# A change to a kernel

A Trainium2 kernel in raw Bass. Each change is traced through the code before it is run; then its result is given, and at the end why.

## The inputs

From the reference program:

~~~python
D_MODEL = 2048
BATCH = 1
SEQ = 256
DEPTH = 1
HEAD_DIM = 128
D_MIX = D_MODEL
N_MIX_HEADS = D_MIX // HEAD_DIM
RET_HEADS = N_MIX_HEADS // 4
GDN_HEADS = (N_MIX_HEADS - RET_HEADS) // 2
MOBA_HEADS = N_MIX_HEADS - RET_HEADS - GDN_HEADS
RET_W = RET_HEADS * HEAD_DIM
GDN_W = GDN_HEADS * HEAD_DIM
MOBA_W = MOBA_HEADS * HEAD_DIM
IN_WIDTH = 4 * RET_W + 4 * GDN_W + 2 * GDN_HEADS + 4 * MOBA_W
RET_CHUNK = 128
GDN_CHUNK = 64
GDN_CONV = 4
MOBA_BLOCK = 256
MOBA_TOP_K = 3
MOBA_Q_BLOCK = 64
RMS_EPS = 1e-6
kernel_name = 'hymba_style_retention_gdn_moba_block'
_drawn_inputs = setup_inputs
def setup_inputs(seed: int = 0) -> dict:
    key = jax.random.key(seed)
    ks = jax.random.split(key, 12)
    f32 = jnp.float32
    x = jax.random.normal(ks[0], (BATCH, SEQ, D_MODEL), f32)
    norm_w = 1.0 + 0.02 * jax.random.normal(ks[1], (DEPTH, D_MODEL), f32)
    w_in = jax.random.normal(ks[2], (DEPTH, D_MODEL, IN_WIDTH), f32) * D_MODEL ** -0.5
    conv_w = jax.random.normal(ks[3], (DEPTH, GDN_CONV, 3 * GDN_W), f32) * GDN_CONV ** -0.5
    a_log = jnp.log(jax.random.uniform(ks[4], (DEPTH, GDN_HEADS), f32, minval=1.0, maxval=16.0))
    dt = jnp.exp(jax.random.uniform(ks[5], (DEPTH, GDN_HEADS), f32,
                                    minval=math.log(1e-3), maxval=math.log(0.1)))
    dt_bias = dt + jnp.log(-jnp.expm1(-dt))
    ret_norm_w = 1.0 + 0.02 * jax.random.normal(ks[6], (DEPTH, RET_HEADS, HEAD_DIM), f32)
    gdn_norm_w = 1.0 + 0.02 * jax.random.normal(ks[7], (DEPTH, HEAD_DIM), f32)
    q_norm_w = 1.0 + 0.02 * jax.random.normal(ks[8], (DEPTH, HEAD_DIM), f32)
    k_norm_w = 1.0 + 0.02 * jax.random.normal(ks[9], (DEPTH, HEAD_DIM), f32)
    w_out = jax.random.normal(ks[10], (DEPTH, D_MIX, D_MODEL), f32) * D_MIX ** -0.5
    return {'x': x, 'norm_w': norm_w, 'w_in': w_in, 'conv_w': conv_w, 'a_log': a_log,
            'dt_bias': dt_bias, 'ret_norm_w': ret_norm_w, 'gdn_norm_w': gdn_norm_w,
            'q_norm_w': q_norm_w, 'k_norm_w': k_norm_w, 'w_out': w_out}
def setup_inputs(seed=0):
    import zlib
    import numpy as np
    out = dict(_drawn_inputs(seed))
    spreads = {}
    factors = {'norm_w': 3.392, 'ret_norm_w': 8.0, 'gdn_norm_w': 8.0, 'q_norm_w': 8.0, 'k_norm_w': 8.0}
    for name, (base, spread) in spreads.items():
        noise = np.random.default_rng([zlib.crc32(name.encode()), seed]).standard_normal(out[name].shape)
        drawn = base * np.exp(spread * noise) if base else spread * noise
        out[name] = jnp.asarray(drawn.astype(out[name].dtype))
    for name, factor in factors.items():
        out[name] = (out[name] * factor).astype(out[name].dtype)
    return out
~~~

## The kernel

This version passes the check below. Parts that the changes do not touch are left out, as marked.

~~~python
from contextlib import ExitStack
import numpy as np
import concourse.bass as bass
from concourse import mybir
F32 = mybir.dt.float32
F32R = mybir.dt.float32r
ALU = mybir.AluOpType
ACT = mybir.ActivationFunctionType
AX = mybir.AxisListType
P = 128
D = 2048
T = 256
C = T // P
KC = D // P
RET, GDN, MOBA = 4, 6, 6
RET_COL = 0
GDN_COL = 4 * RET * P
AB_COL = GDN_COL + 4 * GDN * P
MOBA_COL = AB_COL + 2 * GDN
AB = 2 * GDN
EPS = 1e-6
SCALE = float(P) ** -0.5
CONV = 4
PAD = CONV - 1
TK = 2
TPH = KC // TK
UPT = 4 * TK
HEADS = RET + GDN + MOBA
GROUPS = HEADS + D // 512
NRAW, NSPLIT, LEAD = 8, 4, 3
TILES = GROUPS * TPH
PAIRS = [("gdn", 0), ("gdn", 1), ("gdn", 2), ("ret", 0), ("ret", 1), ("moba", 0), ("moba", 1), ("moba", 2)]
Y_BLOCK = {"ret": 0, "gdn": RET, "moba": RET + GDN}
VEC_LO = (1, 3, 5, 7)
LOW_AT = 4
LEVELS = 7
HALF = P // 2
K_ID, K_UP, K_ONE = 0, P, 2 * P
K_POW = 3 * P
K_FIRST = K_POW + 8
K_LEVEL = K_FIRST
K_DECAY = K_LEVEL + (LEVELS - 1) * P
K_DIST = K_DECAY + RET * P
K_FIRST_T = K_DIST + 3 * P
K_STACK = K_FIRST_T + HALF
K_KDEC = K_STACK + HALF
K_QDEC = K_KDEC + RET
K_COLS = K_QDEC + RET
R_NORM = 0
R_CONV = R_NORM + KC
R_RET = R_CONV + CONV * 3 * GDN
R_GDN = R_RET + RET
R_Q = R_GDN + 1
R_K = R_Q + 1
R_ROWS = R_K + 1
U_GDN = {"gram": 18, "tail": 20, "vtok": 25, "t5": 77}
for _l in range(1, LEVELS):
    U_GDN[f"x{_l}"] = 29 + 8 * _l
    U_GDN[f"y{_l}"] = 33 + 8 * _l
U_GDN.update(x6=81, y6=85, v0=90, s1=95, ks=99, v1=103, o=108)
U_FIRST = 98
U_TAIL = 10
U_RET = {"gram": 18, "s1": 24, "qs": 30, "o": 30, "tr": 46}
U_MOBA = {"nrm": 8, "bc": 16, "score": 22, "pt": 40, "o": 48}
def constants():
    t = np.zeros((P, K_COLS), np.float64)
    p, c = np.arange(P)[:, None], np.arange(P)[None, :]
    t[:, K_ID:K_ID + P] = p == c
    t[:, K_UP:K_UP + P] = p <= c
    t[:, K_ONE:K_ONE + P] = 1
    for l in range(1, LEVELS):
        b = 2 ** l
        t[:, K_LEVEL + (l - 1) * P:K_LEVEL + l * P] = ((p // b) % 2 == 1) & (c // b == p // b - 1)
    for h in range(RET):
        lg = np.log1p(-2.0 ** (-5.0 - h))
        t[:, K_DECAY + h * P:K_DECAY + (h + 1) * P] = np.where(c >= p, np.exp(np.maximum(c - p, 0) * lg), 0) * SCALE
        t[:, K_KDEC + h] = np.exp((P - 1 - np.arange(P)) * lg) * SCALE
        t[:, K_QDEC + h] = np.exp((np.arange(P) + 1) * lg)
    c2 = np.arange(HALF)[None, :]
    t[:, K_FIRST_T:K_FIRST_T + HALF] = np.where((c2 % 2 == 1) & (p % HALF == c2 - 1), -1, 0)
    t[:, K_STACK:K_STACK + HALF] = p % HALF == c2
    s = np.arange(2 * P)[None, :]
    t[:, K_DIST:K_DIST + P] = np.where(c <= p, c - p, -1e30)
    t[:, K_DIST + P:K_DIST + 3 * P] = np.where(s <= p + P, s - p - P, -1e30)
    t[:, K_POW:K_POW + 8] = -0.5
    return t.astype(np.float32)
def layer(nc, x, norm_w, w_in, conv_w, a_log, dt_bias, ret_norm_w, gdn_norm_w, q_norm_w, k_norm_w, w_out,
          table, out):
    ctx = ExitStack()
    with ctx:
        def sb(name, shape, dt=F32):
            return ctx.enter_context(nc.sbuf_tensor(name, shape, dt))
        sems = {}
        def S(name):
            if name not in sems:
                sems[name] = ctx.enter_context(nc.semaphore(name))
            return sems[name]
        w_raw = sb("w_raw", [P, NRAW, TK * 512])
        w_hi = sb("w_hi", [P, NSPLIT, TK * 512], F32R)
        w_lo = sb("w_lo", [P, NSPLIT, TK * 512], F32R)
        hT = sb("hT", [P, KC, 2, T], F32R)
        yT = sb("yT", [P, KC, 2, T], F32R)
        cst = sb("cst", [P, K_COLS])
        prow = sb("prow", [R_ROWS, P])
        pcol = sb("pcol", [P, R_ROWS])
        raw = sb("raw", [P, 2, 4, PAD + T])
# ... lines 107 to 111 left out
        vT = sb("vT", [P, 2, T])
        zg = sb("zg", [P, 2, T])
        dd = sb("dd", [P, 4, P])
        ee = sb("ee", [P, 4, P])
# ... lines 116 to 137 left out
        pj = [ctx.enter_context(nc.psum_tensor(f"pj{s}", [P, 512], F32)) for s in range(4)]
        mx = [ctx.enter_context(nc.psum_tensor(f"mx{s}", [P, 512], F32)) for s in range(4)]
# ... lines 140 to 147 left out
        def h_tmp(k, n=1):
            buf = (cv, th)[k // 2 % 6 // 3]
            at = k // 2 % 3 * 512 + k % 2 * T
            return buf[:, at:at + n * T]
        def four(ap):
            return ap.rearrange("p (n c) -> p n c", c=P)
        def stacked(bank):
            return bank[:, 0:4 * HALF].rearrange("p (n c) -> p n c", n=4)
        A_G, A_BETA, A_GC, A_NGC, A_EGC, A_NEGC, A_GL, A_Z, A_E, A_U, A_L, A_T1, A_T2, A_T3, A_ELAST, A_TB = range(16)
        def chunk_in(h, s, c):
            return raw[:, h, s, PAD + c * P:PAD + (c + 1) * P]
        def lo_count(n, vec):
            v = n // TPH * len(VEC_LO) + sum(q < n % TPH for q in VEC_LO)
            return v if vec else n - v
        def wait_lo(eng, n):
            if n % TPH in VEC_LO:
                eng.wait_ge(S("lo_vec"), lo_count(n + 1, True))
            else:
                eng.wait_ge(S("lo_pool"), lo_count(n + 1, False))
        def wait_used(eng, n):
            g, q = n // TPH, n % TPH
            if q < TPH - 1:
                eng.wait_ge(S("tile_used"), (TPH - 1) * g + q + 1)
            elif g < HEADS:
                eng.wait_ge(S("proj_done"), 4 * (g + 1))
            else:
                eng.wait_ge(S("out_psum"), 2 * (g + 1 - HEADS))
        def evacuated(v):
            head, rest = divmod(v + 6, 64)
            return (head - 1, rest // 2) if 0 < head <= HEADS and rest < 8 and rest % 2 == 0 else None
        def low_part(eng, n, name):
            eng.wait_ge(S("hi_done"), n + 1)
            eng.tensor_tensor(w_lo[:, n % NSPLIT, :], w_raw[:, n % NRAW, :],
                              w_hi[:, n % NSPLIT, :].bitcast(F32), ALU.subtract).then_inc(S(name), 1)
        block = ctx.enter_context(nc.Block())
        @block.sync
        def _(sp):
# ... lines 185 to 210 left out
            def load_x(n):
                g, c = n // 2, n % 2
                if n >= 3:
                    sp.wait_ge(S("out_ready"), n - 2)
                sp.dma_start(cv[:, (n % 3) * 512:(n % 3 + 1) * 512],
                             x[0, c * P:(c + 1) * P, g * 512:(g + 1) * 512]).then_inc(S(f"xr_in{n % 3}"), 16)
            for n in range(TILES):
                load(n)
                group = n // TPH - 1 - HEADS
                if group >= 0 and n % TPH == 3:
                    load_x(2 * group)
                    load_x(2 * group + 1)
# ... lines 223 to 236 left out
        def _(act):
            act.dma_start(prow[R_NORM:R_CONV, :], norm_w[0].rearrange("(k p) -> k p", p=P)).then_inc(S("norm_in"), 16)
            def high_part(n):
                act.wait_ge(S(f"w_in{n % NRAW}"), 16 * TK * (n // NRAW + 1))
                if n >= NSPLIT:
                    wait_used(act, n - NSPLIT)
                act.activation(w_hi[:, n % NSPLIT, :], w_raw[:, n % NRAW, :], ACT.Copy).then_inc(S("hi_done"), 1)
            def evacuate_low(g, s):
                act.wait_ge(S("proj_done"), 4 * g + s + 1)
                act.activation(ev_lo[:, s, :], pj[s][:, T:2 * T], ACT.Copy).then_inc(S("ev_lo_done"), 1)
            def send(n):
                g, c = n // 2, n % 2
                act.wait_ge(S("out_ready"), n + 1)
                act.dma_start(out[0, c * P:(c + 1) * P, g * 512:(g + 1) * 512],
                              sq[:, n % 2].rearrange("p c k t -> p (c k t)")).then_inc(S(f"out_sent{n % 2}"), 16)
            pos = [0]
            def advance(u):
                for v in range(pos[0], min(u, 64 * GROUPS)):
                    if evacuated(v):
                        evacuate_low(*evacuated(v))
                    if v % UPT == 0 and v // UPT + LEAD < TILES:
                        high_part(v // UPT + LEAD)
                    if v > 64 * HEADS and v % 64 == 0:
                        send(2 * (v // 64 - HEADS) - 2)
                        send(2 * (v // 64 - HEADS) - 1)
                pos[0] = max(pos[0], u)
# ... lines 263 to 269 left out
            for k in range(KC):
# ... lines 271 to 273 left out
                if k == 1 or k == 3:
                    high_part(k // 2 + 1)
                if k % 2 and k >= 5:
                    advance(UPT * (k // 2 - 1))
            act.wait_ge(S("wab_in"), 16)
# ... lines 279 to 296 left out
            def gate_tanh(p):
                act.wait_ge(S("evac"), 8 * (p + 1))
                if p:
                    act.wait_ge(S("yf_done"), p)
                act.activation(zg[:, :, :], raw[:, :, 3, PAD:], ACT.Tanh, scale=0.5).then_inc(S("tanh_z"), 1)
            def split_y(p, y0):
                act.wait_ge(S("yf_done"), p + 1)
                act.activation(yT[:, y0:y0 + 2, 0, :], yf[:, :, :], ACT.Copy).then_inc(S("y_hi"), 1)
            def tail(p):
                if p and PAIRS[p - 1][0] == "gdn":
                    split_y(p - 1, Y_BLOCK["gdn"] + 2 * PAIRS[p - 1][1])
            def decay_exp(j):
                act.wait_ge(S("clip_done"), 4 * (j + 1))
                act.activation(ee[:, :, :], dd[:, :, :], ACT.Exp).then_inc(S("exp_decay"), 1)
            def tanh_first(j):
                act.wait_ge(S("conv_v"), 2 * j + 1)
                th3, cv3 = (b[:, :].rearrange("p (h s t) -> p h s t", h=2, s=3) for b in (th, cv))
                act.activation(th3[:, 0], cv3[:, 0], ACT.Tanh, scale=0.5).then_inc(S("tanh_kq"), 1)
            def mix_gdn(p, j, base):
                U = {k: base + v for k, v in U_GDN.items()}
# ... lines 317 to 319 left out
                act.activation(sq[:, 0], kq[:, 0], ACT.Square).then_inc(S("sq"), 1)
                act.wait_ge(S("conv_kq"), 2 * j + 2)
                act.activation(th3[:, 1, 0:2], cv3[:, 1, 0:2], ACT.Tanh, scale=0.5).then_inc(S("tanh_kq"), 1)
                act.wait_ge(S("silu_kq"), 4 * j + 4)
# ... lines 324 to 338 left out
                def widen(dst, src, wide, name):
                    for a in (0, HALF):
                        part = src[a:a + HALF, :, a:a + HALF] if wide else src[a:a + HALF, :, :]
                        act.activation(dst[a:a + HALF, :, a:a + HALF], part, ACT.Copy).then_inc(S(name), 1)
# ... lines 343 to 374 left out
            def squares(p):
                act.wait_ge(S("os_full"), p + 1)
                for n in range(4):
                    act.wait_ge(S("os_sq"), 4 * p + n) if 4 * p + n else None
                    act.activation(xs[:, 0, :], os_[:, n // 2, n % 2, :], ACT.Square,
                                   accum_out=sm[:, 48 + n:49 + n]).then_inc(S("os_sq"), 1)
            def mix_ret(p, j, base):
                U = {k: base + v for k, v in U_RET.items()}
# ... lines 383 to 389 left out
                    act.activation(ktok[:, h, :], mx[2][:, h * P:(h + 1) * P], ACT.Copy,
                                   scale=cst[:, K_KDEC + 2 * j + h:K_KDEC + 2 * j + h + 1]).then_inc(S("r_ktok"), 1)
                advance(U["s1"])
                act.wait_ge(S("r_s1_psum"), j + 1)
                act.activation(st[:, :, :], mx[3][:, 0:2 * P].rearrange("p (h c) -> p h c", h=2), ACT.Copy).then_inc(S("r_st"), 1)
                advance(U["o"])
                act.wait_ge(S("o_psum"), p + 1)
                act.activation(os_[:, :, :, :], mx[2][:, :].rearrange("p (h c e) -> p h c e", h=2, c=C), ACT.Copy).then_inc(S("os"), 1)
                squares(p)
                advance(U["tr"])
                split_y(p, Y_BLOCK["ret"] + 2 * j)
            def mix_moba(p, j, base):
                U = {k: base + v for k, v in U_MOBA.items()}
                lg = th[:, 0:6 * P].rearrange("p (h c) -> p h c", h=2)
                pr = th[:, 6 * P:12 * P].rearrange("p (h c) -> p h c", h=2)
                advance(base + 1)
                for h in range(2):
                    act.wait_ge(S("evac"), 8 * p + 4 * h + 2)
                    act.activation(sq[:, h].rearrange("p c k t -> p (c k t)").rearrange("p (s t) -> p s t", s=2),
                                   raw[:, h, 0:2, PAD:], ACT.Square).then_inc(S("m_sq"), 1)
                gate_tanh(p)
                advance(U["nrm"])
                act.wait_ge(S("m_vtok"), j + 1)
                act.activation(vr[:, :, :], four(mx[1][:, :]), ACT.Copy).then_inc(S("m_vr"), 1)
                advance(U["score"])
                act.wait_ge(S("score"), j + 1)
                for h in range(2):
                    for c in range(C):
                        a, b = (0, P) if c == 0 else (P, 3 * P)
                        act.activation(lg[:, h, a:b], mx[(0, 3)[h]][:, a:b], ACT.Copy,
                                       scale=sm[:, 64 + 4 * h + c:65 + 4 * h + c]).then_inc(S("m_lg"), 1)
                for n in range(4):
                    h, c = n // 2, n % 2
                    a, b = (0, P) if c == 0 else (P, 3 * P)
                    act.wait_ge(S("m_max"), 4 * j + n + 1)
                    act.activation(pr[:, h, a:b], lg[:, h, a:b], ACT.Exp, bias=sm[:, 72 + n:73 + n],
                                   accum_out=sm[:, 76 + n:77 + n]).then_inc(S("m_exp"), 1)
                advance(U["pt"])
                act.wait_ge(S("pt_psum"), 2 * j + 1)
                act.activation(kq[:, 0].rearrange("p c k t -> p (c k t)")[:, 0:3 * P], mx[2][:, 0:3 * P], ACT.Copy).then_inc(S("pt_a"), 1)
                advance(U["o"])
                split_y(p, Y_BLOCK["moba"] + 2 * j)
            advance(U_FIRST)
            decay_exp(0)
            tanh_first(0)
            advance(128)
            for p, (kind, j) in enumerate(PAIRS):
                {"gdn": mix_gdn, "ret": mix_ret, "moba": mix_moba}[kind](p, j, 128 * (p + 1))
                advance(128 * (p + 2))
            advance(64 * GROUPS)
            send(6)
            send(7)
            act.wait_ge(S("out_sent0"), 64)
            act.wait_ge(S("out_sent1"), 64)
        @block.gpsimd
        def _(pool):
            pos = [0]
            def advance(u):
                for v in range(pos[0], min(u, 64 * GROUPS)):
                    n = v // UPT + LEAD
                    if v % UPT == 0 and n < TILES and n % TPH not in VEC_LO:
                        low_part(pool, n, "lo_pool")
                pos[0] = max(pos[0], u)
            def power(dst, src, n):
                return pool.tensor_tensor(sm[:, dst:dst + n], sm[:, src:src + n], cst[:, K_POW:K_POW + n], ALU.pow)
            pool.memset(raw[:, :, :, 0:PAD], 0.0).then_inc(S("pad_zero"), 1)
            pool.memset(mB[:, :, :], 0.0).then_inc(S("wide_zero"), 1)
            pool.memset(gt[:, :, :], 0.0).then_inc(S("wide_zero"), 1)
            pool.wait_ge(S("cst_in"), 16)
            pool.wait_ge(S("ms_done"), 1)
            power(6, 4, 2).then_inc(S("rstd_done"), 1)
            for n in range(LEAD):
                if n not in VEC_LO:
                    low_part(pool, n, "lo_pool")
            advance(56)
            def split_y(p, y0):
                pool.wait_ge(S("y_hi"), p + 1)
                pool.tensor_tensor(yT[:, y0:y0 + 2, 1, :], yf[:, :, :], yT[:, y0:y0 + 2, 0, :].bitcast(F32),
                                   ALU.subtract).then_inc(S("y_lo"), 1)
            def tail(p):
                if p and PAIRS[p - 1][0] == "gdn":
                    split_y(p - 1, Y_BLOCK["gdn"] + 2 * PAIRS[p - 1][1])
            def rms_power(p):
                pool.wait_ge(S("o_ms"), p + 1)
                power(56, 52, 4).then_inc(S("o_pow"), 1)
            def mix_gdn(p, j, base):
                U = {k: base + v for k, v in U_GDN.items()}
                advance(base + 1)
                advance(U["gram"])
                pool.wait_ge(S("g_norm"), j + 1)
                power(32, 24, 8).then_inc(S("g_pow"), 1)
                tail(p)
                advance(U["o"])
                rms_power(p)
            def mix_ret(p, j, base):
                U = {k: base + v for k, v in U_RET.items()}
                advance(base + 1)
                tail(p)
                advance(U["o"])
                rms_power(p)
                advance(U["tr"])
                split_y(p, Y_BLOCK["ret"] + 2 * j)
            def mix_moba(p, j, base):
                U = {k: base + v for k, v in U_MOBA.items()}
                advance(U["nrm"])
                pool.wait_ge(S("m_norm"), j + 1)
                power(64, 80, 8).then_inc(S("m_pow"), 1)
                advance(U["o"])
                split_y(p, Y_BLOCK["moba"] + 2 * j)
            advance(128)
            for p, (kind, j) in enumerate(PAIRS):
                {"gdn": mix_gdn, "ret": mix_ret, "moba": mix_moba}[kind](p, j, 128 * (p + 1))
                advance(128 * (p + 2))
            advance(64 * GROUPS)
        @block.vector
        def _(dve):
            pos = [0]
            def evacuate(g, s):
                dve.wait_ge(S("ev_lo_done"), 4 * g + s + 1)
                if g == 0 and s == 0:
                    dve.wait_ge(S("pad_zero"), 1)
                dve.tensor_tensor(raw[:, g % 2, s, PAD:], pj[s][:, 0:T], ev_lo[:, s, :], ALU.add).then_inc(S("evac"), 1)
            def residual(n):
                g, c = n // 2, n % 2
                dve.wait_ge(S("out_psum"), n + 1)
                dve.wait_ge(S(f"xr_in{n % 3}"), 16 * (n // 3 + 1))
                if n >= 2:
                    dve.wait_ge(S(f"out_sent{n % 2}"), 16 * (n // 2))
                dve.tensor_tensor(sq[:, n % 2].rearrange("p c k t -> p (c k t)"), pj[n % 4][:, :],
                                  cv[:, (n % 3) * 512:(n % 3 + 1) * 512], ALU.add).then_inc(S("out_ready"), 1)
            def advance(u):
                for v in range(pos[0], min(u, 64 * GROUPS)):
                    if evacuated(v):
                        evacuate(*evacuated(v))
                    n = v // UPT + LEAD
                    if v % UPT == LOW_AT and n < TILES and n % TPH in VEC_LO:
                        low_part(dve, n, "lo_vec")
                    if v > 64 * HEADS and v % 64 == 0:
                        residual(2 * (v // 64 - HEADS) - 2)
                        residual(2 * (v // 64 - HEADS) - 1)
                pos[0] = max(pos[0], u)
            for c in range(C):
                dve.wait_ge(S(f"x{c}_in"), 16)
                if c:
                    dve.wait_ge(S("ss_vec"), c)
                dve.scalar_tensor_tensor(junk_v, x_sb[:, c, 1024:], 1.0, x_sb[:, c, 1024:], ALU.mult, ALU.mult,
                                         accum_out=sm[:, 2 * c + 1:2 * c + 2]).then_inc(S("ss_vec"), 1)
            dve.wait_ge(S("ss_vec"), C)
            dve.wait_ge(S("ss_act"), C)
            halves = sm[:, 0:4].rearrange("p (c h) -> p c h", h=2)
            dve.tensor_tensor(sm[:, 8:10], halves[:, :, 0], halves[:, :, 1], ALU.add).then_inc(S("ss2"), 1)
            dve.wait_ge(S("ss2"), 1)
            dve.tensor_scalar(sm[:, 4:6], sm[:, 8:10], 1.0 / D, EPS, ALU.mult, ALU.add).then_inc(S("ms_done"), 1)
            dve.wait_ge(S("norm_psum"), 1)
            dve.tensor_copy(pcol[:, 0:KC], mx[3][:, 0:KC]).then_inc(S("norm_cols"), 1)
            dve.wait_ge(S("rstd_psum"), 1)
            dve.tensor_copy(rstd_row, mx[3][:, 0:T]).then_inc(S("rstd_row"), 1)
            dve.wait_ge(S("rstd_row"), 1)
            def norm_two(b):
                dve.wait_ge(S("hT_psum"), b + 1)
                if b >= 6:
                    dve.wait_ge(S("h_hi"), 2 * (b - 6) + 2)
                    dve.wait_ge(S("h_lo"), 2 * (b - 6) + 2)
                dve.tensor_tensor(h_tmp(2 * b, 2).rearrange("p (k t) -> p k t", k=2),
                                  (pj + mx)[b][:, :].rearrange("p (k t) -> p k t", k=2),
                                  rstd_row.unsqueeze(1).broadcast_to([P, 2, T]), ALU.mult).then_inc(S("h_tmp"), 1)
            norm_two(0)
            norm_two(1)
            for k in range(KC):
# ... lines 559 to 561 left out
                if k < 2:
                    norm_two(k + 2)
                elif k % 2 and k // 2 + 3 < KC // 2:
                    norm_two(k // 2 + 3)
                if k == 3:
# ... lines 567 to 578 left out
            def link(ins):
                steps[0] += 1
                ins.then_inc(S("ab_step"), 1)
                dve.wait_ge(S("ab_step"), steps[0])
            def over_chunks(ap):
                return ap.unsqueeze(1).broadcast_to([P, C, GDN])
# ... lines 585 to 612 left out
            dve.tensor_tensor(sm[:, 22:23], pcol[:, R_Q:R_Q + 1], pcol[:, R_K:R_K + 1], ALU.mult).then_inc(S("wqk0"), 1)
            dve.wait_ge(S("wqk0"), 1)
            dve.tensor_scalar(sm[:, 23:24], sm[:, 22:23], SCALE, None, ALU.mult).then_inc(S("wqk"), 1)
            dve.tensor_scalar(sm[:, 96:96 + RET + 1], pcol[:, R_RET:R_GDN + 1], 0.5, None, ALU.mult).then_inc(S("halfw"), 1)
            def gate(p):
                dve.wait_ge(S("tanh_z"), p + 1)
                dve.scalar_tensor_tensor(zg[:, :, :], zg[:, :, :], 1.0, raw[:, :, 3, PAD:], ALU.add, ALU.mult).then_inc(S("zg"), 1)
            def mean_square(p, gdn):
                dve.wait_ge(S("os_sq"), 4 * p + 4)
                if gdn:
                    dve.tensor_tensor(sm[:, 104:108], sm[:, 48:52], sm[:, 112:116], ALU.mult).then_inc(S("o_ms0"), 1)
                    dve.wait_ge(S("o_ms0"), p + 1)
                    dve.tensor_scalar(sm[:, 52:56], sm[:, 104:108], EPS, None, ALU.add).then_inc(S("o_ms"), 1)
                else:
                    dve.tensor_scalar(sm[:, 52:56], sm[:, 48:52], 1.0 / P, EPS, ALU.mult, ALU.add).then_inc(S("o_ms"), 1)
            def norm_out(p, gdn):
                dve.wait_ge(S("o_pow"), p + 1)
                if gdn:
                    dve.tensor_tensor(sm[:, 60:64], sm[:, 56:60], sm[:, 108:112], ALU.mult).then_inc(S("o_fac"), 1)
                else:
                    dve.tensor_copy(sm[:, 60:64], sm[:, 56:60]).then_inc(S("o_fac"), 1)
                dve.wait_ge(S("o_fac"), p + 1)
                dve.tensor_tensor(on[:, :, :, :].rearrange("p h c e -> p (h c) e"), os_[:, :, :, :].rearrange("p h c e -> p (h c) e"),
                                  sm[:, 60:64].unsqueeze(2).broadcast_to([P, 4, P]), ALU.mult).then_inc(S("on"), 1)
            def tail(p):
                if p and PAIRS[p - 1][0] == "gdn":
                    gated_pair(p - 1, mx[2], [sm[:, 96 + RET:97 + RET]] * 2)
            def tail_norm(p):
                if p and PAIRS[p - 1][0] == "gdn":
                    norm_out(p - 1, True)
            th3, cv3 = (b[:, :].rearrange("p (h s t) -> p h s t", h=2, s=3) for b in (th, cv))
            def conv(p, j, h, s):
                dst = cv3[:, h, {0: 1, 1: 0, 2: 2}[s]]
                dve.wait_ge(S("evac"), 8 * p + 4 * h + s + 1)
                for k in range(CONV):
                    tap = pcol[:, R_CONV + k * 3 * GDN + s * GDN + 2 * j + h:][:, 0:1]
                    if k == 0:
                        ins = dve.tensor_scalar(dst, raw[:, h, s, 0:T], tap, None, ALU.mult)
                    else:
                        conv_step[0] += 1
                        ins.then_inc(S("conv_step"), 1)
                        dve.wait_ge(S("conv_step"), conv_step[0])
                        ins = dve.scalar_tensor_tensor(dst, raw[:, h, s, k:k + T], tap, dst, ALU.mult, ALU.add)
                return ins
            def conv_kq(p, j, h):
                conv(p, j, h, 1).then_inc(S("conv_one"), 1)
                conv(p, j, h, 0).then_inc(S("conv_kq"), 1)
            def silu_kq(j, h):
                dve.wait_ge(S("tanh_kq"), 2 * j + h + 1)
                for i in range(2):
                    dve.scalar_tensor_tensor(kq[:, h, :, i, :], th3[:, h, i].rearrange("p (c t) -> p c t", c=C), 1.0,
                                             cv3[:, h, i].rearrange("p (c t) -> p c t", c=C), ALU.add, ALU.mult).then_inc(S("silu_kq"), 1)
            def decay_clip(j):
                dve.wait_ge(S("gcb"), j + 1)
                for n in range(4):
                    h, c = n // 2, n % 2
                    dve.tensor_scalar(dd[:, n, :], mx[3][:, n * P:(n + 1) * P], ab[:, A_NGC, c, 2 * j + h:2 * j + h + 1], 0.0,
                                      ALU.add, ALU.min).then_inc(S("clip_done"), 1)
            def decay_mask(j):
                dve.wait_ge(S("exp_decay"), j + 1)
                dve.tensor_tensor(er[:, :, :], ee[:, :, :], upper.unsqueeze(1).broadcast_to([P, 4, P]), ALU.mult).then_inc(S("er1"), 1)
            def mix_gdn(p, j, base):
                U = {k: base + v for k, v in U_GDN.items()}
                advance(base + 1)
                conv(p, j, 1, 1).then_inc(S("conv_one"), 1)
                conv(p, j, 1, 0).then_inc(S("conv_kq"), 1)
                tail_norm(p)
                silu_kq(j, 1)
                conv(p, j, 1, 2).then_inc(S("conv_v"), 1)
                advance(base + 9)
                dve.wait_ge(S("tanh_v"), j + 1)
                dve.scalar_tensor_tensor(vT[:, :, :], th3[:, :, 2], 1.0, cv3[:, :, 2], ALU.add, ALU.mult).then_inc(S("silu_v"), 1)
                advance(U["gram"])
                dve.wait_ge(S("gram"), j + 1)
                dve.tensor_scalar(sm[:, 24:32], mx[3][:, 2 * P:2 * P + 8], 4 * EPS, None, ALU.add).then_inc(S("g_norm"), 1)
                tail(p)
                dve.wait_ge(S("g_pow"), j + 1)
                rk = sm[:, 32:40].rearrange("p (n k) -> p n k", k=2)[:, :, 0]
                rq = sm[:, 32:40].rearrange("p (n k) -> p n k", k=2)[:, :, 1]
                nk = sm[:, 24:32].rearrange("p (n k) -> p n k", k=2)[:, :, 0]
                dve.wait_ge(S("er1"), j + 1)
                dve.tensor_tensor(ee[:, :, :], er[:, :, :], rk.unsqueeze(2).broadcast_to([P, 4, P]), ALU.mult).then_inc(S("er2"), 1)
                dve.scalar_tensor_tensor(sm[:, 40:44], nk, 0.5, rk, ALU.mult, ALU.mult).then_inc(S("g_scalars"), 1)
                dve.tensor_scalar(sm[:, 108:112], rq, SCALE, None, ALU.mult).then_inc(S("g_q"), 1)
                dve.wait_ge(S("g_q"), j + 1)
                dve.scalar_tensor_tensor(sm[:, 112:116], sm[:, 108:112], 1.0 / P, sm[:, 108:112], ALU.mult, ALU.mult).then_inc(S("g_q2"), 1)
                for h in range(2):
                    dve.tensor_tensor(sm[:, 44 + 2 * h:46 + 2 * h], rk[:, 2 * h:2 * h + 2], ab[:, A_BETA, :, 2 * j + h], ALU.mult).then_inc(S("g_b"), 1)
                dve.wait_ge(S("g_b"), 2 * j + 2)
                dve.wait_ge(S("er2"), j + 1)
                for n in range(4):
                    at = (n % 2) * T
                    dve.scalar_tensor_tensor(mT[:, n, :], mx[n // 2][:, at:at + P], sm[:, 44 + n:45 + n], ee[:, n, :],
                                             ALU.mult, ALU.mult).then_inc(S("mt"), 1)
                dve.wait_ge(S("mt"), 4 * j + 4)
                for a in (0, HALF):
                    first = cst[a:a + HALF, K_FIRST_T:K_FIRST_T + HALF].unsqueeze(1).broadcast_to([HALF, 4, HALF])
                    dve.tensor_tensor(gs[a:a + HALF, :, :], mT[a:a + HALF, :, a:a + HALF], first, ALU.mult).then_inc(S("gs_pairs"), 1)
                dve.wait_ge(S("gs_pairs"), 2 * j + 2)
                stack = cst[:, K_STACK:K_STACK + HALF].unsqueeze(1).broadcast_to([P, 4, HALF])
                dve.tensor_tensor(gs[:, :, :], gs[:, :, :], stack, ALU.add).then_inc(S("gs"), 1)
                def turn(l):
                    dve.wait_ge(S("gs"), 6 * j + l + 1)
                    dve.transpose(gm[:, :, :].rearrange("p n c -> p (n c)"), gs[:, :, :].rearrange("p n c -> p (n c)")).then_inc(S("gm"), 1)
                turn(0)
                for h in range(2):
                    dve.tensor_tensor(aT[:, 2 * h:2 * h + 2, :], mx[h][:, :].rearrange("p (c k t) -> p c k t", c=C, k=2)[:, :, 1],
                                      ee[:, 2 * h:2 * h + 2, :], ALU.mult).then_inc(S("at"), 1)
                for h in range(2):
                    dve.scalar_tensor_tensor(sm[:, 116 + h:117 + h], rk[:, 2 * h:2 * h + 1], ab[:, A_ELAST, 0, 2 * j + h:2 * j + h + 1],
                                             sm[:, 44 + 2 * h:45 + 2 * h], ALU.mult, ALU.mult).then_inc(S("g_el"), 1)
                gate(p)
                for l in range(1, LEVELS):
                    advance(U[f"x{l}"])
                    dve.wait_ge(S("x_psum"), (LEVELS - 1) * j + l)
                    mask = cst[:, K_LEVEL + (l - 1) * P:K_LEVEL + l * P].rearrange("p (a c) -> p a c", a=2)
                    dve.tensor_tensor(xs[:, :, :].rearrange("p n (a c) -> p n a c", a=2),
                                      stacked(mx[0]).unsqueeze(2).broadcast_to([P, 4, 2, HALF]),
                                      mask.unsqueeze(1).broadcast_to([P, 4, 2, HALF]), ALU.mult).then_inc(S("xs"), 1)
                    advance(U[f"y{l}"])
                    dve.wait_ge(S("y_psum"), (LEVELS - 1) * j + l)
                    if l < LEVELS - 1:
                        dve.tensor_tensor(gs[:, :, :], gs[:, :, :], stacked(mx[1]), ALU.subtract).then_inc(S("gs"), 1)
                        if l < 5:
                            turn(l)
                        if j + 1 < GDN // 2:
                            if l == 1:
                                decay_clip(j + 1)
                            elif l == 2:
                                decay_mask(j + 1)
                            elif l == 5:
                                conv(p + 1, j + 1, 0, 1).then_inc(S("conv_one"), 1)
                    else:
                        dve.tensor_scalar(gt[0:HALF, :, HALF:P], stacked(mx[1])[0:HALF], -1.0, None, ALU.mult).then_inc(S("gt_done"), 1)
                        if j + 1 < GDN // 2:
                            conv(p + 1, j + 1, 0, 0).then_inc(S("conv_kq"), 1)
                advance(U["v0"])
                dve.wait_ge(S("v0_psum"), j + 1)
                dve.wait_ge(S("g_el"), 2 * j + 2)
                for h in range(2):
                    dve.tensor_scalar(v0s[:, h, :], mx[3][:, h * P:(h + 1) * P], sm[:, 116 + h:117 + h], None, ALU.mult).then_inc(S("v0s"), 1)
                advance(U["ks"])
                dve.wait_ge(S("ks_psum"), j + 1)
                dve.wait_ge(S("vr"), 4 * j + 4)
                for h in range(2):
                    dve.scalar_tensor_tensor(vr[:, 2 * h + 1, :], mx[0][:, h * P:(h + 1) * P], ab[:, A_NEGC, 1, 2 * j + h:2 * j + h + 1],
                                             vr[:, 2 * h + 1, :], ALU.mult, ALU.add).then_inc(S("vr1"), 1)
                if j + 1 < GDN // 2:
                    conv(p + 1, j + 1, 0, 2).then_inc(S("conv_v"), 1)
                advance(U["o"])
                dve.wait_ge(S("os"), p + 1)
                for h in range(2):
                    ins = dve.scalar_tensor_tensor(os_[:, h, 1, :], mx[0][:, (2 + h) * P:(3 + h) * P], ab[:, A_EGC, 1, 2 * j + h:2 * j + h + 1],
                                                   os_[:, h, 1, :], ALU.mult, ALU.add)
                ins.then_inc(S("os_full"), 1)
                if j + 1 < GDN // 2:
                    silu_kq(j + 1, 0)
                mean_square(p, True)
            def gated_pair(p, psum, weights):
                dve.wait_ge(S("otr"), p + 1)
                dve.wait_ge(S("zg"), p + 1)
                for h in range(2):
                    ins = dve.scalar_tensor_tensor(yf[:, h, :], psum[:, h * T:(h + 1) * T], weights[h], zg[:, h, :], ALU.mult, ALU.mult)
                    if h == 1:
                        ins.then_inc(S("yf_done"), 1)
            def mix_ret(p, j, base):
                U = {k: base + v for k, v in U_RET.items()}
                advance(base + 1)
                tail_norm(p)
                tail(p)
                gate(p)
                advance(U["gram"])
                dve.wait_ge(S("r_gram"), j + 1)
# ... lines 786 to 797 left out
                norm_out(p, False)
                advance(U["tr"])
                gated_pair(p, mx[0], [sm[:, 96 + 2 * j + h:97 + 2 * j + h] for h in range(2)])
            def mix_moba(p, j, base):
                U = {k: base + v for k, v in U_MOBA.items()}
                lg = th[:, 0:6 * P].rearrange("p (h c) -> p h c", h=2)
                pr = th[:, 6 * P:12 * P].rearrange("p (h c) -> p h c", h=2)
                advance(base + 1)
                gate(p)
                advance(U["nrm"])
                dve.wait_ge(S("m_nrm"), j + 1)
                dve.tensor_scalar(sm[:, 80:88], mx[3][:, 0:8], 1.0 / P, EPS, ALU.mult, ALU.add).then_inc(S("m_norm"), 1)
                advance(U["bc"])
                dve.wait_ge(S("m_bc"), j + 1)
                for h in range(2):
                    dve.scalar_tensor_tensor(vT[:, h, :], raw[:, h, 1, PAD:], sm[:, 23:24], mx[2][:, h * T:(h + 1) * T], ALU.mult, ALU.mult).then_inc(S("knT"), 1)
                advance(U["score"])
                for h in range(2):
                    head = 2 * j + h
                    slope = 2.0 ** (-8.0 * (head + 1) / MOBA)
                    dve.wait_ge(S("m_lg"), 4 * j + 2 * h + 2)
                    dve.scalar_tensor_tensor(lg[:, h, :], cst[:, K_DIST:K_DIST + 3 * P], slope, lg[:, h, :], ALU.mult, ALU.add).then_inc(S("m_alibi"), 1)
                    dve.wait_ge(S("m_alibi"), 2 * j + h + 1)
                    for c in range(C):
                        a, b = (0, P) if c == 0 else (P, 3 * P)
                        n = 2 * h + c
                        dve.tensor_reduce(sm[:, 72 + n:73 + n], lg[:, h, a:b], AX.X, ALU.max, negate=True).then_inc(S("m_max"), 1)
                for h in range(2):
                    dve.wait_ge(S("m_exp"), 4 * j + 2 * h + 2)
                    dve.reciprocal(sm[:, 88 + 2 * h:90 + 2 * h], sm[:, 76 + 2 * h:78 + 2 * h]).then_inc(S("m_rec"), 1)
                    dve.wait_ge(S("m_rec"), 2 * j + h + 1)
                    for c in range(C):
                        a, b = (0, P) if c == 0 else (P, 3 * P)
                        n = 2 * h + c
                        dve.tensor_scalar(pr[:, h, a:b], pr[:, h, a:b], sm[:, 88 + n:89 + n], None, ALU.mult).then_inc(S("m_prob"), 1)
                advance(U["pt"])
                dve.wait_ge(S("pt_psum"), 2 * j + 2)
                dve.tensor_copy(kq[:, 1].rearrange("p c k t -> p (c k t)")[:, 0:3 * P], mx[0][:, 0:3 * P]).then_inc(S("pt_v"), 1)
                advance(U["o"])
                dve.wait_ge(S("otr"), p + 1)
                dve.wait_ge(S("zg"), p + 1)
                dve.scalar_tensor_tensor(yf[:, :, :], mx[1][:, :].rearrange("p (h t) -> p h t", h=2), 0.5, zg[:, :, :],
                                         ALU.mult, ALU.mult).then_inc(S("yf_done"), 1)
            conv_step = [0]
            conv_kq(0, 0, 0)
            advance(U_FIRST)
            decay_clip(0)
            advance(U_FIRST + 4)
            conv(0, 0, 0, 2).then_inc(S("conv_v"), 1)
            decay_mask(0)
            silu_kq(0, 0)
            advance(128)
            for p, (kind, j) in enumerate(PAIRS):
                {"gdn": mix_gdn, "ret": mix_ret, "moba": mix_moba}[kind](p, j, 128 * (p + 1))
                advance(128 * (p + 2))
            advance(64 * GROUPS)
            residual(6)
            residual(7)
        @block.tensor
        def _(pe):
            pos = [0]
            def unit(v):
                g, t = v // 64, v // UPT
                n, r = t, v % UPT
                if r == 0:
                    wait_lo(pe, n)
                hi = w_hi[:, n % NSPLIT, :].rearrange("p (k c) -> p k c", k=TK)
                lo = w_lo[:, n % NSPLIT, :].rearrange("p (k c) -> p k c", k=TK)
                if g < HEADS:
                    s, k = r // TK, r % TK
                    kc = (t % TPH) * TK + k
                    first, last = kc == 0, kc == KC - 1
                    if first and g == 0:
                        pe.wait_ge(S("h_tmp"), s + 1)
                    if g == 0 and s == 0:
                        pe.wait_ge(S("h_lo"), kc + 1)
                    if first and g:
                        pe.wait_ge(S("evac"), 4 * (g - 1) + s + 1)
                    cols = slice(s * P, (s + 1) * P)
                    def low(**kw):
                        return pe.matmul(pj[s][:, 0:T], lo[:, k, cols], hT[:, kc, 0, :], **kw)
                    def high(**kw):
                        return pe.matmul(pj[s][:, :], hi[:, k, cols], hT[:, kc].rearrange("p a t -> p (a t)"), **kw)
                    if last:
                        low(start=False, stop=False)
                        ins = high(start=False, stop=True)
                        ins.then_inc(S("proj_done"), 1)
                    else:
                        high(start=first, stop=False)
                        ins = low(start=False, stop=False)
                else:
                    k, c, half = r // 4, r // 2 % 2, r % 2
                    kc = (t % TPH) * TK + k
                    first, last = kc == 0, kc == KC - 1
                    bank = pj[(2 * (g - HEADS) + c) % 4]
                    if first and half == 0:
                        if g == HEADS:
                            pe.wait_ge(S("evac"), 4 * (HEADS - 1) + c + 1)
                        elif g == HEADS + 1:
                            pe.wait_ge(S("evac"), 4 * (HEADS - 1) + c + 3)
                        elif g >= HEADS + 2:
                            pe.wait_ge(S("out_ready"), 2 * (g - HEADS - 2) + c + 1)
                    if kc % 2 == 0 and half == 0 and c == 0 and g == HEADS:
                        block_ready(kc // 2)
                    tok = slice(c * P, (c + 1) * P)
                    if half == 0:
                        ins = pe.matmul(bank[:, :], yT[:, kc, 0, tok], hi[:, k, :], start=first, stop=False)
                    else:
                        pe.matmul(bank[:, :], yT[:, kc, 1, tok], hi[:, k, :], start=False, stop=False)
                        ins = pe.matmul(bank[:, :], yT[:, kc, 0, tok], lo[:, k, :], start=False, stop=last)
                        if last:
                            ins.then_inc(S("out_psum"), 1)
                if r == UPT - 1 and not last:
                    ins.then_inc(S("tile_used"), 1)
            def block_ready(b):
                order = {"ret": 3, "gdn": 0, "moba": 5}
                kind = "ret" if b < 2 else "gdn" if b < 5 else "moba"
                p = order[kind] + b - {"ret": 0, "gdn": 2, "moba": 5}[kind]
                pe.wait_ge(S("y_lo"), p + 1)
            def stream(u):
                for v in range(pos[0], min(u, 64 * GROUPS)):
                    unit(v)
                pos[0] = max(pos[0], u)
            def x_blocks(b, c):
                for k in range(2 * b, 2 * b + 2):
                    ins = pe.transpose((pj + mx)[b][:, k % 2 * T + c * P:k % 2 * T + (c + 1) * P],
                                       x_sb[:, c, k * P:(k + 1) * P], ident)
                return ins
# ... lines 926 to 963 left out
            def decay_rows(j):
                if j:
                    pe.wait_ge(S("ktok"), j)
                for n in range(4):
                    h, c = n // 2, n % 2
                    ins = pe.matmul(mx[3][:, n * P:(n + 1) * P], ab[:, A_GC, c, 2 * j + h:2 * j + h + 1].broadcast_to([P, P]), ident,
                                    start=True, stop=True)
                ins.then_inc(S("gcb"), 1)
            def mix_gdn(p, j, base):
                U = {k: base + v for k, v in U_GDN.items()}
# ... lines 974 to 997 left out
                def col(bank, n):
                    return bank[:, n * HALF:(n + 1) * HALF]
                for l in range(1, LEVELS):
# ... lines 1001 to 1019 left out
                    ins.then_inc(S("y_psum"), 1)
                    if l == 1 and j + 1 < GDN // 2:
                        decay_rows(j + 1)
                    if l == LEVELS - 2:
# ... lines 1024 to 1060 left out
            def tail(p, u):
                if p and PAIRS[p - 1][0] == "gdn":
                    stream(u)
                    out_transposes(p - 1, mx[2])
            def out_transposes(p, bank):
                pe.wait_ge(S("on"), p + 1)
                for n in range(4):
                    ins = pe.transpose(bank[:, n * P:(n + 1) * P], on[:, n // 2, n % 2, :], ident)
                ins.then_inc(S("otr"), 1)
            def mix_ret(p, j, base):
                U = {k: base + v for k, v in U_RET.items()}
# ... lines 1072 to 1102 left out
            def mix_moba(p, j, base):
                U = {k: base + v for k, v in U_MOBA.items()}
# ... lines 1105 to 1143 left out
                ins.then_inc(S("otr"), 1)
            stream(U_FIRST)
            pe.wait_ge(S("gc_done"), 1)
            decay_rows(0)
# ... lines 1148 to 1152 left out
_INS = ['x', 'norm_w', 'w_in', 'conv_w', 'a_log', 'dt_bias', 'ret_norm_w', 'gdn_norm_w', 'q_norm_w', 'k_norm_w',
        'w_out']
def kernel(**inputs):
# ... lines 1156 to 1161 left out
    for name in _INS:
        a = _np.ascontiguousarray(inputs[name])
        arrays[f"in_{name}_dram"] = a
        args.append(nc.dram_tensor(f"in_{name}_dram", a.shape, _mybir.dt.from_np(a.dtype), kind="ExternalInput").ap())
    arrays["table_dram"] = constants()
    args.append(nc.dram_tensor("table_dram", (P, K_COLS), F32, kind="ExternalInput").ap())
    args.append(nc.dram_tensor("out_0_dram", (1, T, D), F32, kind="ExternalOutput").ap())
# ... lines 1169 to 1172 left out
~~~

## The check

Each version is built for the chip and then run in the instruction-level simulator with its race detector on. The run must end, and the outputs must be finite and agree with the reference within bounds. A version can fail by a data race, a semaphore race, a deadlock, NaN or inf, wrong values, a read of memory that it has not written, or a refusal by the build. The simulator fills memory that was never written with NaN and refuses most reads of bytes that still belong to an earlier tile. The race detector takes semaphore waits and drains, with what follows from them, as order. Queue order serves between TensorE's matmuls and transposes, except in the row-tile case below; on another engine it does not order a compute instruction's write after an earlier compute instruction's read, whatever the distance. It also counts as data races, when nothing orders them, two engines on one PSUM bank and 32-partition quadrant, reads included; two matmuls from different row tiles of one tiling mode into one bank and quadrant; and two Pool instructions in which different Q7 cores both read or both write the same 16 partitions, the cores being counted from each operand's start partition. A wait on an engine's compute instruction covers its earlier compute instructions. Most reads of SBUF or PSUM bytes last written under another tensor's name are refused, padding included.

## Change 1, to the kernel above

~~~diff
--- before.py
+++ after.py
@@ -58,7 +58,7 @@
     U_GDN[f"x{_l}"] = 29 + 8 * _l
     U_GDN[f"y{_l}"] = 33 + 8 * _l
 U_GDN.update(x6=81, y6=85, v0=90, s1=95, ks=99, v1=103, o=108)
-U_FIRST = 98
+U_FIRST = 94
 U_TAIL = 10
 U_RET = {"gram": 18, "s1": 24, "qs": 30, "o": 30, "tr": 46}
 U_MOBA = {"nrm": 8, "bc": 16, "score": 22, "pt": 40, "o": 48}
@@ -431,6 +431,7 @@
                 split_y(p, Y_BLOCK["moba"] + 2 * j)
             advance(U_FIRST)
             decay_exp(0)
+            advance(U_FIRST + 18)
             tanh_first(0)
             advance(128)
             for p, (kind, j) in enumerate(PAIRS):
@@ -508,6 +509,8 @@
                 dve.wait_ge(S("ev_lo_done"), 4 * g + s + 1)
                 if g == 0 and s == 0:
                     dve.wait_ge(S("pad_zero"), 1)
+                if g >= 2 and s == 3:
+                    dve.wait_ge(S("zg"), g // 2)
                 dve.tensor_tensor(raw[:, g % 2, s, PAD:], pj[s][:, 0:T], ev_lo[:, s, :], ALU.add).then_inc(S("evac"), 1)
             def residual(n):
                 g, c = n // 2, n % 2
@@ -654,9 +657,6 @@
                         dve.wait_ge(S("conv_step"), conv_step[0])
                         ins = dve.scalar_tensor_tensor(dst, raw[:, h, s, k:k + T], tap, dst, ALU.mult, ALU.add)
                 return ins
-            def conv_kq(p, j, h):
-                conv(p, j, h, 1).then_inc(S("conv_one"), 1)
-                conv(p, j, h, 0).then_inc(S("conv_kq"), 1)
             def silu_kq(j, h):
                 dve.wait_ge(S("tanh_kq"), 2 * j + h + 1)
                 for i in range(2):
@@ -721,7 +721,6 @@
                 for h in range(2):
                     dve.scalar_tensor_tensor(sm[:, 116 + h:117 + h], rk[:, 2 * h:2 * h + 1], ab[:, A_ELAST, 0, 2 * j + h:2 * j + h + 1],
                                              sm[:, 44 + 2 * h:45 + 2 * h], ALU.mult, ALU.mult).then_inc(S("g_el"), 1)
-                gate(p)
                 for l in range(1, LEVELS):
                     advance(U[f"x{l}"])
                     dve.wait_ge(S("x_psum"), (LEVELS - 1) * j + l)
@@ -735,6 +734,8 @@
                         dve.tensor_tensor(gs[:, :, :], gs[:, :, :], stacked(mx[1]), ALU.subtract).then_inc(S("gs"), 1)
                         if l < 5:
                             turn(l)
+                        if l == 3:
+                            gate(p)
                         if j + 1 < GDN // 2:
                             if l == 1:
                                 decay_clip(j + 1)
@@ -839,12 +840,14 @@
                 dve.scalar_tensor_tensor(yf[:, :, :], mx[1][:, :].rearrange("p (h t) -> p h t", h=2), 0.5, zg[:, :, :],
                                          ALU.mult, ALU.mult).then_inc(S("yf_done"), 1)
             conv_step = [0]
-            conv_kq(0, 0, 0)
             advance(U_FIRST)
             decay_clip(0)
-            advance(U_FIRST + 4)
+            conv(0, 0, 0, 1).then_inc(S("conv_one"), 1)
+            conv(0, 0, 0, 0).then_inc(S("conv_kq"), 1)
+            advance(U_FIRST + 10)
             conv(0, 0, 0, 2).then_inc(S("conv_v"), 1)
             decay_mask(0)
+            advance(U_FIRST + 18)
             silu_kq(0, 0)
             advance(128)
             for p, (kind, j) in enumerate(PAIRS):
~~~

### Trace

1. Hunks in order.
 - `U_FIRST` goes from 98 to 94, which moves the first stop of the ACT, DVE and PE streams.
 - ACT gains `advance(U_FIRST + 18)` (112) between `decay_exp(0)` and `tanh_first(0)`.
 - `evacuate` gains a wait on `zg` for g >= 2, s == 3, before writing `raw[:, g % 2, 3, PAD:]`.
 - The helper `conv_kq` is removed.
 - In the DVE `mix_gdn`, `gate(p)` moves from before the level loop to l == 3, after `turn(3)`. It touches zg, raw s=3, `tanh_z` and `zg`.
 - In the DVE prologue, the s=1 and s=0 convolutions move behind `decay_clip(0)`, the stop 98+4 becomes 94+10 = 104, and `advance(112)` precedes `silu_kq(0, 0)`.

2. `evacuated(v)` gives g=0 at v = 58, 60, 62, 64, g=1 at 122..128, g=2 at 186, 188, 190, 192, and g=15 at 1018..1024. The stops 94, 104 and 112 therefore fall between evacuations. Ending at 94 leaves tile 11 (v 88..95) with r = 6, 7 to do. `decay_rows(0)` then writes mx[3], while those units accumulate in pj[3], a different bank. The zero region is per bank, as the Trainium skill's PSUM page states, so the open group is untouched.

3. Does the prologue deadlock?
 - DVE: `advance(94)`, then `decay_clip(0)` waits for gcb >= 1. PE reaches that after `stream(94)` and gc_done. The DVE instructions that produce gc_done are in left-out lines ahead of `advance(U_FIRST)`.
 - ACT: the last high part before v = 94 is high_part(14) at v = 88, which waits on tile 10, finished by PE at v = 87. That lies before the end of `stream(94)`. Its `decay_exp(0)` then waits for clip_done >= 4, which DVE reaches with nothing more from ACT.
 - The DVE convolutions wait for evac >= 2 and >= 1, both met by v = 60.
 - DVE `advance(104)` meets v = 100, where low_part(15) (15 % 8 = 7) waits for hi_done >= 16. ACT issues high_part(15) at v = 96, inside its new `advance(112)`, before `tanh_first`. That needs tile_used >= 11, which is PE at v = 95, after `decay_rows(0)`.
 - PE units 94 and 95 need no new DVE result. Lines 1148 to 1152, which hold the following stream call, are left out.

4. The rest of that chain: ACT v = 104 issues high_part(16), waiting on tile 12 (tile_used >= 12), PE at v = 103. Tile 12 takes its low half from Pool, which runs `advance(128)` without a mix wait. The load of tile 16 is in left-out lines, and the tile sequence itself is unchanged. ACT then waits for conv_v >= 1. DVE gives it after `advance(104)`, which needs only hi_done >= 16. DVE's second stretch, 104..111, has v = 108 with n = 16, not a vector tile, so nothing blocks. `silu_kq(0, 0)` then gets tanh_kq >= 1. No cycle shows in the printed lines.

5. Are the prologue operands still ordered? `tanh_first` reads cv3[:, 0] for all three slices but waits only on conv_v >= 1. DVE issues s=1, s=0, then s=2, and a wait on the last covers the earlier ones. The loss of the old order between the first two convolutions and `decay_clip` matters only to a reader that waits on clip_done. `decay_exp` reads dd alone. The taps read `raw[:, 0, s, ...]` after the evac wait, and the padding after `pad_zero`, which the first evacuation awaited.

6. cv also served as h_tmp. Could a convolution overwrite it under a reader? Each conv waits for an evacuation, which stands behind ev_lo_done, proj_done, and PE's `h_lo` >= kc + 1, up to 16. So every split of h is finished. Moving the convolutions later only adds order. `conv_step = [0]` still precedes the first conv, and conv_one, conv_kq and conv_v keep their counts. No printed call of the removed helper remains.

7. `decay_mask(0)` waits for exp_decay >= 1, and ACT issues that exp before its `advance(112)`, so the new stretch does not hold it. Could PE overwrite mx[3] while `decay_clip(0)` reads it? PE's mix work on pair 0 is left out. Its kq operands can exist only after `silu_kq`, issued after the clips and behind exp_decay, which itself required clip_done 4.

8. Moved `gate(p)`, p = 0, base 128. `y3` is 33 + 24 = 57, so DVE has advanced to v < 185 when the gate is issued. It waits for tanh_z >= 1. ACT's call site of `gate_tanh` is left out, but that wait was formerly met before x1, so asking for it later adds no demand. The gate reads raw[:, 0:2, 3]. Evacuation g=2, s=3 is at v = 192, reached by the advance to y4 = 193, after the gate in program order.

9. Does anything else order the gate's read before that write? x4's psum wait rests on gm from `turn(3)`, issued before the gate, so it does not cover the gate. Queue order on DVE does not order a write after a read under the check. The new line `dve.wait_ge(S("zg"), g // 2)` does: g=2 gives 1, the increment of gate(0). It also covers the ACT read of raw s=3, since gate(0) waited for tanh_z.

10. Can that wait block itself?
 - g=3, s=3, v = 256: value 1, present.
 - g=4, v = 320: needs 2. gate(1) is issued at 256 + 57 = 313.
 - g=6, v = 448: needs 3. gate(2) is issued at 441. `if l == 3` stands outside the `j + 1` condition, so j = 2 gets it.
 - g=7, v = 512, opening `mix_ret(3)`: needs 3, present.
 - g=8, v = 576: needs 4. gate(3) follows `advance(513)`.
 - g=15, v = 1024, in the `advance(1025)` of moba p = 7: needs 7, present.
 All increments of zg come from DVE in order, one per gate, so no two sources can meet the wait.

11. What did the old early wait on tanh_z cover for DVE in l = 1..3?
 - xs: the ACT scratch writes of the previous `squares` are awaited through os_sq in `mean_square`.
 - dd at l = 1: ACT's reads were awaited by exp_decay >= j + 1 in `decay_mask(j)`.
 - er at l = 2: its DVE read in er2 was awaited by `er2`.
 - ee: ACT's next exp waits for clip_done of clips issued after the aT reads.
 - gm and gs: the PE products feed y_psum, awaited each level. The exact waits of the ACT widening are left out.
 None of these printed paths needs tanh_z.

12. zg itself: ACT writes it after yf_done >= p, behind the last gated_pair reads. `gated_pair(p)` waits for zg >= p + 1, and for gdn pairs it runs in the next pair's tail, after level 3. In `mix_ret(3)`, tail needs zg >= 3, given by gate(2). The gate's operands are unchanged and in SBUF.

13. Weighing: no printed path gives a fault. The riskiest access is the write of `raw[:, 0, 3, PAD:]` at v = 192 against the late gate's read, and the added wait for zg >= 1 closes it. The next risk is the prologue handshake of steps 3 and 4, closed by high_part(15) standing in ACT's stretch before its conv_v wait. The remaining doubt lies in left-out PE and ACT lines. The forecast is that the version should pass.

Verdict before the run: it passes the check (chance of passing: 88 in 100).

### Result

The version passed the check.

## Why change 1 passed

A near version failed with a data race:

~~~text
RaceCondition: Single-core race (core 0)
WRITE(raw) without proper synchronization with prior op READ(raw) which is DVE instruction #141, but this WRITE is only synchronized with DVE instructions through #140.
Prior Instruction I-1991 : DVE TensorScalarPtr wait:S[tanh_z]>=1 out=[dt.float32@zg_set:[[512, 128], [1, 512]]] in=[dt.float32@zg_set:[[512, 128], [1, 512]], 1, dt.float32@raw_set+780:[[2072, 128], [1036, 2], [1, 256]]] op0=AluOpType.add reverse0=False op1=AluOpType.mult reverse1=False apply_transpose=False is_tensor_scalar_addr=False is_scalar_tensor_tensor=True is_tensor_tensor_scan=False negate_second_output=False  update:S[zg]++1
[cut]
~~~

From that version to this one:

~~~diff
--- before.py
+++ after.py
@@ -510,4 +510,6 @@
                 if g == 0 and s == 0:
                     dve.wait_ge(S("pad_zero"), 1)
+                if g >= 2 and s == 3:
+                    dve.wait_ge(S("zg"), g // 2)
                 dve.tensor_tensor(raw[:, g % 2, s, PAD:], pj[s][:, 0:T], ev_lo[:, s, :], ALU.add).then_inc(S("evac"), 1)
             def residual(n):
~~~

The weakest place is the gate of the first GDN pair. `gate(p)` now stands after `turn(l)` at `l == 3`, where it reads `raw[:, :, 3, PAD:]`. With base 128 it is issued after `advance` to 185. The move to y4 = 193 then takes v = 192, where `evacuate(2, 3)` overwrites `raw[:, 0, 3, PAD:]`.

In the kernel before the change the gate preceded the whole level loop, so the later `x_psum` and `y_psum` waits, resting on DVE work issued after the gate, covered its read. After the move, the level-4 product rests on `turn(3)`, issued just before the gate, and no longer covers it.

The deciding rule is the check's own: DVE queue order does not order a write after an earlier read. The near version lacks only the wait in `evacuate`. Its message names the read, `raw_set+780` (slot 3 of both heads) with `update:S[zg]++1`, as DVE #141, and says that the write was ordered only through #140. The write is not named; it is likely `evacuate(2, 3)`.

`dve.wait_ge(S("zg"), g // 2)` asks for 1 there, exactly that gate's increment. Every later demand finds its gate already issued: 2 at v = 320, 3 at 448 and 512, 4 at 576, 7 at 1024. The wait therefore cannot block itself.

On a chip. No chip run of this version is shown, and a pass in the simulator leaves that open.

The trace in hindsight. The forecast was right. Step 9 decided it, placing the level-4 wait behind `turn(3)` and the new `zg` wait in front of the overwrite; step 10 showed that this wait always has its increment. The near version's message confirms step 9's claim that nothing else covers the read.

Steps 3, 4, 7, 8 and 11 leaned partly on left-out lines: the stream after `decay_rows(0)`, the loads, PE's first mix work, the ACT call of `gate_tanh`, and the widening waits. The pass settles in the simulator that the new prologue does not deadlock and that those paths bring no reported race.

To carry over. When a read is moved later on a DVE stream that also refills the same buffer, find the first refill after the new place and check that a semaphore raised by that read or by later compute work is awaited before it, or that an explicit drain stands between. Then check that each waited count is issued earlier on the stream.
